# A change to a kernel

A Trainium2 kernel in raw Bass. Each change is traced through the code before it is run; then its result is given, and at the end why.

## The inputs

From the reference program:

~~~python
D_MODEL = 1024
BATCH = 1
SEQ = 512
DEPTH = 1
GRID_W = 64
CTX_LEN = 256
RET_HEADS = 4
RET_DK = 128
RET_DV = 128
RET_CHUNK = 128
GLA_HEADS = 4
GLA_DK = 64
GLA_DV = 128
GLA_RANK = 16
GLA_TAU = 16.0
GLA_CHUNK = 64
RET_WIDTH = RET_HEADS * RET_DV
GLA_WIDTH = GLA_HEADS * GLA_DV
D_MIX = RET_WIDTH + GLA_WIDTH
D_FF = 2816
N_MOD = 9
ROPE_BASE = 10000.0
EPS = 1e-6
IN_WIDTHS = (RET_HEADS * RET_DK, RET_HEADS * RET_DK, RET_WIDTH, RET_WIDTH,
             GLA_HEADS * GLA_DK, GLA_HEADS * GLA_DK, GLA_WIDTH, GLA_WIDTH, GLA_RANK, GLA_RANK)
IN_COLS = sum(IN_WIDTHS)
IN_SPLITS = tuple(int(v) for v in np.cumsum(IN_WIDTHS)[:-1])
N_ATTN_HEADS = 8
HEAD_DIM = 64
ATTN_WIDTH = N_ATTN_HEADS * HEAD_DIM
N_RG_BLOCKS = 8
RG_WIDTH = 512
RG_BLOCK = RG_WIDTH // N_RG_BLOCKS
MIX_WIDTH = ATTN_WIDTH + RG_WIDTH
IN_COLS_2 = 3 * ATTN_WIDTH + 2 * RG_WIDTH
DILATED_PATTERNS = ((128, 1), (512, 4), (2048, 16))
BAND_BLOCK = 64
ROPE_THETA = 10000.0
CONV_WIDTH = 4
RG_C = 8.0
def setup_inputs(seed=0):
    out = dict(first_inputs(seed))
    for name, value in second_inputs(seed + 1).items():
        if name != "x":
            out[name + "_2"] = value
    return out
def setup_inputs(seed=0):
    import zlib
    import numpy as np
    out = dict(_drawn_inputs(seed))
    spreads = {}
    factors = {'norm1_w': 5.843,
     'ret_norm_w': 6.61,
     'gla_norm_w': 6.976,
     'norm3_w': 6.271,
     'rg_a_b_2': 8.0,
     'rg_x_b_2': 8.0,
     'norm_cross_g_2': 8.0,
     'norm_mem_g_2': 6.988,
     'norm_mlp_g_2': 5.491}
    for name, (base, spread) in spreads.items():
        noise = np.random.default_rng([zlib.crc32(name.encode()), seed]).standard_normal(out[name].shape)
        drawn = base * np.exp(spread * noise) if base else spread * noise
        out[name] = jnp.asarray(drawn.astype(out[name].dtype))
    for name, factor in factors.items():
        out[name] = (out[name] * factor).astype(out[name].dtype)
    return out
~~~

## The kernel

This version passes the check below. Parts that the changes do not touch are left out, as marked.

~~~python
import math
from contextlib import ExitStack
import numpy as np
import concourse.bass as bass
from concourse import mybir
P = 128
D = 1024
KC = D // P
LAT, CTX = 512, 256
TOK = LAT + CTX
HALF = TOK // 2
DFF = 2816
FF = DFF // P
FF_GROUPS = (8, 8, 6)
assert sum(FF_GROUPS) == FF
DFF2 = 4096
NMOD = 9
# ... lines 18 to 20 left out
ADA_RING = 3
ADA_PE = 16
ADA_COLS = ADA_PE * P
# ... lines 24 to 42 stand in the diff
P_FFN1 = 0
P_WIN = P_FFN1 + N_FFN1
L1_OUTS = len(L1_SIZES) * KC
# ... lines 46 to 54 left out
VEC_WIDTHS = dict(norm1_w=8, norm2_w=8, norm3_w=8, final_norm_w=8, norm_mix_g_2=8, norm_cross_g_2=8, norm_mem_g_2=8,
                  norm_mlp_g_2=8, norm_final_g_2=8, ada_b=72, ret_norm_w=4, gla_norm_w=4, gla_gate_b_f=2,
                  gla_gate_b_b=2, conv_b_2=4, conv_w_2=16, rg_a_b_2=8, rg_x_b_2=8, rg_lambda_2=8)
VEC_AT, _n = {}, 0
for _k, _w in VEC_WIDTHS.items():
    VEC_AT[_k] = _n
    _n += _w
N_VEC = _n
# ... lines 63 to 92 left out
def build(nc, x_t, ctx_t, cond, ada_t, vecs, panels, lr_w, gate_w, decays, rope_grid, u_tab, level_masks, diag2, ident_h,
# ... lines 94 to 97 left out
    with ExitStack() as stack:
# ... lines 99 to 102 left out
        R_RAW, R_HI, R_LO, R_XL, R_XC, R_H, R_G = 0, 16 * KB, 32 * KB, 48 * KB, 64 * KB, 72 * KB, 120 * KB
        R_TMP, R_ADA, R_VEC = 168 * KB, 180 * KB, 202 * KB
# ... lines 105 to 114 left out
        g1_hi = at("g1_hi", 4 * TOK, R_G, f32r)
        g1_lo = at("g1_lo", 4 * TOK, R_G + 12 * KB, f32r)
        h32 = [at(f"h32_{kc}", TOK, R_G + (18 + 6 * (kc % 4) + 3 * (kc // 4)) * KB) for kc in range(KC)]
        t_hi = [at(f"t_hi{j}", 3 * HALF, R_G + 24 * KB + j * 4608, f32r) for j in range(4)]
        t_lo_at = [R_G + 42 * KB] + [R_MORE + j * 4608 for j in range(3)]
        t_lo = [at(f"t_lo{j}", 3 * HALF, t_lo_at[j], f32r) for j in range(4)]
        t32 = [at(f"t32_{j}", 3 * HALF, t_lo_at[j]) for j in range(4)]
# ... lines 122 to 126 left out
        prod = at("prod", 2 * TOK, R_TMP + 6 * KB)
# ... lines 128 to 135 left out
        mods = at("mods", 2 * NMOD * KC, R_VEC + 800)
        scales = at("scales", 5 * KC, R_VEC + 1408)
        gates = at("gates", 4 * KC, R_VEC + 1664)
# ... lines 139 to 237 left out
        ada_used = sem("ada_used")
# ... lines 239 to 243 left out
        act_chain, dve_chain = sem("act_chain"), sem("dve_chain")
        mods_ready = sem("mods_ready")
        silu_done, up_evac, ghi_done, g_ready, down_evac = (sem(n) for n in ("silu_done", "up_evac", "ghi_done", "g_ready", "down_evac"))
# ... lines 247 to 274 left out
        h32_done, t_sums, t_rounded, t_ready, t4_rounded, t4_ready = (
            sem(n) for n in ("h32_done", "t_sums", "t_rounded", "t_ready", "t4_rounded", "t4_ready"))
# ... lines 277 to 304 left out
        def vcol(name, j=0, n=1):
            return vec[:, VEC_AT[name] + j:VEC_AT[name] + j + n]
        def mod(row, part):
            c = (row * NMOD + part) * KC
            return mods[:, c:c + KC]
        class Norm:
            def __init__(self, n, T, A, B, last=False):
                self.n, self.T, self.A, self.B, self.last = n, T, A, B, last
                self.xn0 = {4: 3, 7: 4}.get(n, n) * KC
# ... lines 314 to 322 left out
        def md(row, part):
            return lambda kc: mods[:, (row * NMOD + part) * KC + kc:(row * NMOD + part) * KC + kc + 1]
        def vc(name):
            return lambda kc: vcol(name, kc)
        norms = [Norm(0, TOK, (sc(0), sc(1)), (md(0, 0), md(1, 0))),
                 Norm(1, TOK, (sc(2), sc(3)), (md(0, 3), md(1, 3))),
                 Norm(2, LAT, (sc(4),), (md(0, 6),)),
                 Norm(3, LAT, (vc("final_norm_w"),), None, True),
                 Norm(4, LAT, (sc(0),), None),
                 Norm(5, LAT, (vc("norm_cross_g_2"),), None),
                 Norm(6, LAT, (vc("norm_mlp_g_2"),), None),
                 Norm(7, LAT, (vc("norm_final_g_2"),), None, True)]
        H_BEFORE = [sum(8 for m in norms[:n] if not m.last) for n in range(9)]
        def hidden_groups():
            f, rows = 0, []
            f = FF
            for layer, (p0, T, sizes, gated) in ((1, (P_FFN2, LAT, FF_GROUPS, True)), (2, (P_MLP, LAT, (8,) * 4, False))):
                p, o = p0, L1_OUTS + (KC, 6 * KC)[layer - 1]
                for n, g in enumerate(sizes):
# ... lines 342 to 348 left out
        squares = [prod[:, 0:TOK], act_a[:, TOK:2 * TOK]]
        def ada_rows(k):
            return 2 * min(k, ADA_BOTH) + max(k - ADA_BOTH, 0)
# ... lines 352 to 362 stand in the diff
            return 4 * (m % 2) + 1
        def bank_y(m):
            return 4 * (m % 2) + 2
        def bank_z(m):
            return 4 * (m % 2) + 3
        def raw_block(m, row, half):
            c = (pair_panel(m) + row) % RING * PANEL + half * 512
# ... lines 370 to 381 left out
        def outputs_of(A):
            return (o_hi, o_lo) if A is SELF else (co_hi, co_lo)
        def attention_items(heads, q, k, v, dk, keys, n0, p0, s0):
            return dict(heads=heads, q=q, k=k, v=v, dk=dk, keys=keys, n0=n0, h0=p0, s0=s0, n=heads * LT)
# ... lines 386 to 391 left out
        def prob_cols(A, hd):
            if A is SELF:
# ... lines 394 to 397 left out
        def item(A, n):
            if A is SELF:
# ... lines 400 to 406 left out
        WIN_BANK = {n: 2 * (first % RING) for n, (_, first, _) in enumerate(WIN)}
# ... lines 408 to 417 left out
        def _(sp):
# ... lines 419 to 435 left out
            def ada_load(k):
                j = (k - ADA_PE) % ADA_RING
                if k >= ADA_PE + ADA_RING:
                    sp.wait_ge(ada_used, ada_rows(k - ADA_RING + 1))
                sp.dma_start(ada_w[:, j * D:(j + 1) * D], ada_t[k]).then_inc(ada_ready[j], 16)
            def first_panel(p):
                s = p % RING
# ... lines 443 to 452 stand in the diff
                    ada_load(k)
                late = [k for k in ADA_OF[st] if k - ADA_RING in ADA_OF[st]]
                for k in ADA_OF[st]:
                    if k not in late:
                        ada_load(k)
# ... lines 458 to 467 left out
        def _(pool):
# ... lines 469 to 494 left out
            def low_operand(m, j):
                if j < 6:
                    pool.wait_ge(s_hi, 6 * m + j + 1)
                else:
                    pool.wait_ge(hi_done, pair_panel(m) + 2)
# ... lines 500 to 505 left out
            low_part(1, 1)
            pool.wait_ge(h_ready, KC)
# ... lines 508 to 514 stand in the diff
                    low_part(d, L1_DOWN[n] + d)
            with pool.Fori(P_WIN // RING, P_WOUT // RING) as i:
                for s in range(RING):
# ... lines 518 to 527 left out
        def _(act):
            chain = [0]
            def link(ins):
                chain[0] += 1
                ins.then_inc(act_chain, 1)
                act.wait_ge(act_chain, chain[0])
            def round_panel(s, turn, p_done=None):
                act.wait_ge(raw_ready[s], turn * 16)
                if p_done is not None:
# ... lines 537 to 539 left out
            def round_ahead(p0, i, c):
                q = p0 + c + 2
                round_panel(q % RING, i + (q // RING + 1), i * RING + (q - RING))
            def square(m, kc):
                if m.n == 0:
                    act.wait_ge(x_loaded, 32)
                else:
                    act.wait_ge(down_evac, x_final(m.n) + kc + 1)
# ... lines 548 to 553 left out
            def scaled_hi(m, kc):
                act.wait_ge(down_evac, x_final(m.n) + kc + 1)
# ... lines 556 to 560 left out
            def square_both(kc):
# ... lines 562 to 564 left out
                plain, scaled = (act_a[:, 0:LAT], prod[:, TOK:TOK + LAT]) if kc == 0 else (a[:, 0:LAT] for a in squares)
                act.activation(plain, x, ACT.Square).then_inc(sq_ready, 1)
                act.activation(scaled, x, ACT.Square, scale=vcol("final_norm_w", kc)).then_inc(sq_ready, 1)
# ... lines 568 to 573 left out
            def memory_hi():
                for kc in range(KC):
                    act.activation(h_hi[:, KC * LAT + kc * CTX:KC * LAT + (kc + 1) * CTX], x_ctx[:, kc * CTX:(kc + 1) * CTX], ACT.Copy,
                                   scale=vcol("norm_mem_g_2", kc)).then_inc(mem_hi, 1)
# ... lines 578 to 583 left out
            def norm(m):
# ... lines 585 to 594 left out
                for kc in range(KC):
                    act.wait_ge(xn_ready, m.xn0 + kc + 1)
                    b = (kc % 2) * TOK
                    for j, (_, n, c0, _) in enumerate(m.segs()):
                        o = h_hi[:, m.at(kc, c0):m.at(kc, c0) + n]
                        if m.B is None:
                            ins = act.activation(o, prod[:, b + c0:b + c0 + n], ACT.Copy)
                        else:
                            ins = act.activation(o, prod[:, b + c0:b + c0 + n], ACT.Identity, bias=m.B[j](kc))
                    ins.then_inc(hhi_done, 1)
                    if m.n == 0:
                        for j, (_, n, c0, _) in enumerate(m.segs()):
                            ins = act.activation(h32[kc][:, c0:c0 + n], prod[:, b + c0:b + c0 + n], ACT.Identity, bias=m.B[j](kc))
# ... lines 608 to 610 left out
            def hidden_up(G):
# ... lines 612 to 614 left out
                def hidden(i, early=False):
                    for u in range(f_per):
# ... lines 617 to 622 left out
                        if not G["gated"]:
                            act.wait_ge(up_evac, f + 3)
                            act.activation(prod[:, b:b + T], act_a[:, b:b + T], ACT.Square)
                            act.activation(g_hi[:, ds(fo, T)], act_a[:, b:b + T], ACT.Square).then_inc(ghi_done, 1)
                            continue
                        act.wait_ge(panel_done, done(G["p_up"] + i * RING + u * per_f))
                        act.wait_ge(up_evac, f + 1)
# ... lines 630 to 632 left out
                        act.wait_ge(up_evac, f + 3)
                        act.activation(g_hi[:, ds(fo, T)], prod[:, b:b + T], ACT.Copy).then_inc(ghi_done, 1)
# ... lines 635 to 639 left out
            def first_rounded(f):
                act.wait_ge(panel_done, done(2 * f))
                act.wait_ge(up_evac, f + 2)
                act.activation(columns_of(act_a, 0, TOK), outputs(4 * (f % 2), TOK), ACT.Silu).then_inc(silu_done, 1)
# ... lines 644 to 662 stand in the diff
                else:
                    act.wait_ge(panel_done, done(p - 1))
                ins = act.activation(half_slot(whi, j), operand(m, j), ACT.Copy)
                if j < 6:
                    ins.then_inc(s_hi, 1)
                else:
                    ins.then_inc(hi_done, 2)
            def round_next(m, j):
                if not last_pair(m):
                    round_operand(m + 1, j)
                    return
                d = {1: 0, 3: 1, 5: 2, 6: 3}.get(j)
                if d is not None:
                    q = L1_DOWN[pair_group(m)] + d
                    round_panel(q % RING, q // RING + 1)
            def pair_products(m):
# ... lines 679 to 695 left out
                round_next(m, 4)
                act.wait_ge(prod_done, 6 * m + 6)
                round_next(m, 5)
# ... lines 699 to 705 stand in the diff
                act.activation(g1_hi[:, c + HALF:c + TOK], v, ACT.Copy).then_inc(ghi_done, 1)
            def first_layer():
                for f in range(L1_SIZES[0]):
                    first_rounded(f)
                act.wait_ge(panel_done, done(L1_DOWN[0] - 1))
                for e in range(2):
                    act.activation(late_halves(h_hi, e), t4[e][:, :].rearrange("p (k n) -> p k n", k=2), ACT.Copy).then_inc(t4_rounded, 1)
# ... lines 713 to 723 stand in the diff
                for o in range(2, KC):
                    square(norms[1], o)
            def hidden_down(G):
# ... lines 727 to 732 left out
            def outputs_and_squares(p0, m):
# ... lines 734 to 737 left out
                for o in range(KC):
                    q = p0 + o + 2
# ... lines 740 to 763 left out
            def gate_step(n):
# ... lines 765 to 769 left out
                elif 2 <= n < 6:
# ... lines 771 to 774 left out
                    for b in range(2):
                        ins = act.activation(gate_y[:, b * HALF:(b + 1) * HALF], bank(1 + 4 * hp + 2 * b, HALF), ACT.Identity,
                                             bias=vcol(("gla_gate_b_f", "gla_gate_b_b")[d], hp))
# ... lines 778 to 781 left out
            def round_for(p0, p1, first, n_p):
                for q in range(p0 + first + (2 if first == 0 else 3), min(p0 + first + n_p + 3, p1 + 2)):
# ... lines 784 to 1034 left out
            def merged(A, c):
                act.wait_ge(a_values, 2 * c + 2 if A is SELF else A["h0"] + c + 1)
# ... lines 1037 to 1126 left out
        def _(dve):
            chain = [0]
            def link(ins):
                chain[0] += 1
                ins.then_inc(dve_chain, 1)
                dve.wait_ge(dve_chain, chain[0])
            def ada_products(k, w, rows, rows_done):
                for r in range(rows):
                    dve.wait_ge(ada_used, rows_done + r)
                    dve.scalar_tensor_tensor(out=ada_prod[:, :], in0=w, scalar=1.0, in1=cond_b[:, r * D:(r + 1) * D], op0=ALU.mult,
                                             op1=ALU.mult, accum_out=mods[:, r * NMOD * KC + k:r * NMOD * KC + k + 1]).then_inc(ada_used, 1)
            def ada_chunk(k):
                s = (k - ADA_PE) % ADA_RING
                dve.wait_ge(ada_ready[s], ((k - ADA_PE) // ADA_RING + 1) * 16)
                ada_products(k, ada_w[:, s * D:(s + 1) * D], 2 if k < ADA_BOTH else 1, ada_rows(k))
            def add_bias(parts, rows):
                n = (parts[1] - parts[0]) * KC
                for r in range(rows):
                    c = (r * NMOD + parts[0]) * KC
                    link(dve.tensor_tensor(mods[:, c:c + n], mods[:, c:c + n], vcol("ada_b", parts[0] * KC, n), ALU.add))
            def norm_scale(j, row, part, w):
                link(dve.scalar_tensor_tensor(scales[:, j * KC:(j + 1) * KC], mod(row, part), 1.0, vcol(w, 0, KC), ALU.add, ALU.mult))
            def add_squares(m, kc):
                if kc == KC - 1 and m.apart:
                    dve.sem_inc(sum_done, 1)
                    return
                dve.wait_ge(sq_ready, m.n * KC + kc + 1)
                if kc >= 2:
                    dve.wait_ge(sum_done, m.n * (KC - 1) + kc - 1)
                dve.tensor_tensor(act_a[:, 0:m.T], act_a[:, 0:m.T], squares[kc % 2][:, 0:m.T], ALU.add).then_inc(sum_done, 1)
            def add_both(kc):
# ... lines 1158 to 1161 left out
                dve.tensor_tensor(prod[:, TOK:TOK + LAT], prod[:, TOK:TOK + LAT], squares[1][:, 0:LAT], ALU.add).then_inc(sum_done, 1)
# ... lines 1163 to 1184 left out
            def norm(m):
# ... lines 1186 to 1188 left out
                for kc in range(KC + 1):
                    if kc < KC:
# ... lines 1191 to 1193 left out
                        for j, (xs, n, c0, _) in enumerate(m.segs()):
                            o = xs[:, kc * n:(kc + 1) * n] if m.last else prod[:, b + c0:b + c0 + n]
# ... lines 1196 to 1198 left out
                    if kc > 0 and not m.last:
# ... lines 1200 to 1203 left out
                        for j, (_, n, c0, _) in enumerate(m.segs()):
                            sl = slice(m.at(k, c0), m.at(k, c0) + n)
                            src = prod[:, b + c0:b + c0 + n]
                            if m.B is None:
# ... lines 1208 to 1213 left out
            def mix_weights():
                dve.tensor_tensor(scales[:, 0:KC], vcol("final_norm_w", 0, KC), vcol("norm_mix_g_2", 0, KC), ALU.mult)
# ... lines 1216 to 1219 left out
            def memory_lo():
                for kc in range(KC):
                    dve.wait_ge(mem_hi, kc + 1)
                    sl, src = slice(KC * LAT + kc * CTX, KC * LAT + (kc + 1) * CTX), x_ctx[:, kc * CTX:(kc + 1) * CTX]
                    ins = dve.scalar_tensor_tensor(h_lo[:, sl], src, vcol("norm_mem_g_2", kc), h_hi[:, sl].bitcast(f32), ALU.mult, ALU.subtract)
# ... lines 1225 to 1228 left out
            def final_rows():
                dve.wait_ge(rstd_ready, 5)
                for kc in range(KC):
                    x = x_lat[:, kc * LAT:(kc + 1) * LAT]
                    dve.scalar_tensor_tensor(x, x, vcol("final_norm_w", kc), bank(3), ALU.mult, ALU.mult).then_inc(xn_ready, 1)
            def hidden_up(G):
# ... lines 1235 to 1237 left out
                with dve.Fori(0, G["g"] // f_per) as i:
                    for u in range(f_per):
# ... lines 1240 to 1245 left out
                        if G["gated"]:
                            dve.tensor_tensor(columns_of(prod, b, T), columns_of(act_a, b, T), outputs(4 * u + 2, T), ALU.mult).then_inc(up_evac, 1)
                        else:
                            dve.scalar_tensor_tensor(act_a[:, b:b + T], outputs(2 * u, T), 0.0, r_rows[:, :], ALU.max, ALU.mult)\
                                .then_inc(up_evac, 1)
                        dve.wait_ge(ghi_done, f + 1)
                        fo = (i * f_per + u) * TOK
                        dve.tensor_tensor(g_lo[:, ds(fo, T)], prod[:, b:b + T], g_hi[:, ds(fo, T)].bitcast(f32), ALU.subtract)\
# ... lines 1254 to 1262 stand in the diff
                    link(dve.tensor_tensor(d1, b1[:, HALF:TOK], b1[:, 0:HALF], ALU.subtract))
                    dve.tensor_tensor(d3, b2[:, HALF:TOK], b1[:, HALF:TOK], ALU.subtract)
                    link(dve.tensor_tensor(d2, b2[:, HALF:TOK], d1, ALU.subtract))
                    dve.tensor_tensor(d4, b2[:, 0:HALF], d2, ALU.subtract).then_inc(t_sums, 1)
            def token_low(j):
                dve.wait_ge(t_rounded, j + 1)
                dve.tensor_tensor(t_lo[j][:, :], t32[j][:, :], t_hi[j][:, :].bitcast(f32), ALU.subtract).then_inc(t_ready, 1)
            def first_output(f):
                dve.wait_ge(panel_done, done(2 * f + 1))
                dve.wait_ge(silu_done, f + 1)
                dve.tensor_tensor(columns_of(prod, 0, TOK), columns_of(act_a, 0, TOK), outputs(4 * (f % 2) + 2, TOK), ALU.mult).then_inc(up_evac, 1)
                dve.wait_ge(ghi_done, f + 1)
                sl = slice(f * TOK, (f + 1) * TOK)
                dve.tensor_tensor(g1_lo[:, sl], prod[:, 0:TOK], g1_hi[:, sl].bitcast(f32), ALU.subtract).then_inc(g_ready, 1)
            def weight_sums(m, part):
                a11, a12, a21, a22 = (raw_block(m, r, c) for r, c in ((0, 0), (0, 1), (1, 0), (1, 1)))
                if part == 0:
                    p = pair_panel(m)
# ... lines 1281 to 1286 left out
                elif part == 1:
                    dve.wait_ge(s_lo, 6 * m + 1)
                    dve.wait_ge(s_made, 4 * m + 2)
                    dve.tensor_tensor(a11, a21, a11, ALU.subtract).then_inc(s_made, 1)
                else:
                    dve.wait_ge(s_lo, 6 * m + 4)
# ... lines 1293 to 1299 stand in the diff
                dve.tensor_tensor(v, v, up_b[:, HALF:TOK], ALU.mult).then_inc(up_evac, 1)
                dve.wait_ge(g1_rounded, m + 1)
                dve.tensor_tensor(g1_lo[:, c:c + HALF], x, g1_hi[:, c:c + HALF].bitcast(f32), ALU.subtract)
                dve.wait_ge(ghi_done, f + 1)
                dve.tensor_tensor(g1_lo[:, c + HALF:c + TOK], v, g1_hi[:, c + HALF:c + TOK].bitcast(f32), ALU.subtract).then_inc(g_ready, 1)
# ... lines 1305 to 1315 left out
            def first_down(n, o):
                c, q = o % RING, L1_DOWN[n] + o // 2
                if o % 2 == 0:
                    dve.wait_ge(out_half, 4 * n + o // 2 + 1)
                else:
                    dve.wait_ge(panel_done, done(q))
                dve.wait_ge(down_evac, n * KC + o + 1)
# ... lines 1323 to 1330 stand in the diff
                for d in range(4):
                    if ada[d] is not None:
                        ada_chunk(ada[d])
                    if d == 1 and nxt is not None:
                        weight_sums(nxt, 1)
                    if d == 3 and nxt is not None:
# ... lines 1337 to 1370 stand in the diff
                        .then_inc(t4_ready, 1)
# ... lines 1372 to 1380 stand in the diff
                        for k in ada[:1]:
                            ada_chunk(k)
                        if not last_pair(m):
                            weight_sums(m + 1, 1)
# ... lines 1385 to 1391 stand in the diff
                def output(o, c):
                    dve.wait_ge(panel_done, done(G["p_down"] + o))
                    dve.wait_ge(down_evac, G["o0"] + o + 1)
                    if G["gated"]:
                        ins = add(x_lat[:, ds(o * LAT, LAT)], bank(2 * c), gates[:, ds(o + 3 * KC, 1)])
# ... lines 1397 to 1399 left out
                    ins.then_inc(down_evac, 1)
# ... lines 1401 to 1404 left out
                if G["last"]:
                    for o in range(KC):
# ... lines 1407 to 1409 left out
                        elif o:
                            add_squares(norms[(3, 7)[G["layer"] - 1]], o)
# ... lines 1412 to 1433 left out
            def residual(p0, o0, gate, m):
                for o in range(KC):
                    dve.wait_ge(panel_done, done(p0 + o))
                    dve.wait_ge(down_evac, o0 + o + 1)
                    dst = x_lat[:, o * LAT:(o + 1) * LAT]
                    if gate is None:
                        ins = dve.tensor_tensor(dst, bank(2 * (o % RING)), dst, ALU.add)
                    else:
                        ins = dve.scalar_tensor_tensor(dst, bank(2 * (o % RING)), gates[:, gate * KC + o:gate * KC + o + 1], dst, ALU.mult, ALU.add)
                    ins.then_inc(down_evac, 1)
                    if m.late:
                        dve.wait_ge(down_evac, x_final(m.n) + o + 1)
                        scaled_lo(m, o)
                    if o:
                        add_squares(m, o)
            def head_norm_step(j, t):
# ... lines 1450 to 1453 left out
                elif t == 3:
# ... lines 1455 to 1719 left out
            def attention(A):
# ... lines 1721 to 1723 left out
                for n in range(A["n"] + 1):
# ... lines 1725 to 1747 left out
                    if A is SELF and n % 8 == 6 and n >= 16:
                        low_output(A, n // 8 - 2)
                    if A is CROSS and n % LT == LT - 1 and n >= LT:
                        low_output(A, n // LT - 1)
                for c in range(2 if A is SELF else HEADS - 1, HEADS):
# ... lines 1753 to 1758 left out
            def rg_convolution(c):
                dve.wait_ge(win2_evac, c + 1)
                u_in, o = ru[:, c * LAT:(c + 1) * LAT], uc[:, c * LAT:(c + 1) * LAT]
                w = [vcol("conv_w_2", 4 * k + c) for k in range(4)]
                link(dve.tensor_scalar(o, u_in, w[2], vcol("conv_b_2", c), ALU.mult, ALU.add))
# ... lines 1764 to 1795 left out
            dve.sem_inc(up_evac, 2)
            dve.sem_inc(g_ready, 2)
            dve.sem_inc(down_evac, KC)
# ... lines 1799 to 1801 left out
            dve.sem_inc(ada_used, 2 * ADA_PE)
            for kc in range(1, KC):
                add_squares(norms[0], kc)
            token_factors(norms[0])
            dve.wait_ge(ada_mods, 1)
            for r in range(2):
                c = r * NMOD * KC
                src = bank(4).rearrange("p (q j x) -> p j q x", q=4, j=ADA_TILES)[:, :, :, r]
                link(dve.tensor_tensor(mods[:, c:c + ADA_PE].rearrange("p (j q) -> p j q", q=4), src,
                                       vcol("ada_b", 0, ADA_PE).rearrange("p (j q) -> p j q", q=4), ALU.add))
            norm_scale(0, 0, 1, "norm1_w")
# ... lines 1813 to 1826 stand in the diff
            gla()
            residual(P_WOUT, L1_OUTS, 2, norms[2])
            norm(norms[2])
            mix_weights()
            for G in GROUPS[0:3]:
# ... lines 1832 to 1838 left out
                elif G["n"] == 1:
# ... lines 1840 to 1849 left out
            for c in range(RING):
                dve.wait_ge(panel_done, done(P_CO + c))
                for o in (2 * c, 2 * c + 1):
                    dve.wait_ge(down_evac, L1_OUTS + 5 * KC + o + 1)
                    dst = x_lat[:, o * LAT:(o + 1) * LAT]
                    dve.tensor_tensor(dst, bank(o), dst, ALU.add).then_inc(down_evac, 1)
                for o in (2 * c, 2 * c + 1):
                    dve.wait_ge(down_evac, x_final(6) + o + 1)
                    scaled_lo(norms[6], o)
                for o in (2 * c, 2 * c + 1):
                    if o:
                        add_squares(norms[6], o)
# ... lines 1862 to 1868 left out
        def _(pe):
# ... lines 1870 to 1873 left out
            def panel_product(s, banks, act_hi, act_lo, cols, n_k=KC, ready=None, off=0, at_=h_at):
                for kc in range(n_k):
                    if ready is not None:
# ... lines 1877 to 1879 left out
                    for j, (wt, a) in enumerate(order):
# ... lines 1881 to 1884 left out
            def first_pair(p0, banks, h_base, cols, at_=h_at, hi=h_hi, lo=h_lo, late=None):
                for c in range(2):
                    pe.wait_ge(lo_done, p0 + c + 1)
# ... lines 1888 to 1963 left out
            def rounded_first(s, cols, at_):
                pe.wait_ge(hi_done, s + 1)
                for part, (wt, acts) in enumerate(((whi, (h_hi, h_lo)), (wlo, (h_hi,)))):
                    if part:
                        pe.wait_ge(lo_done, s + 1)
                    for kc in range(KC):
                        w = slice(s * PANEL + kc * P, s * PANEL + (kc + 1) * P)
                        for j, a in enumerate(acts):
# ... lines 1972 to 1975 left out
            def first_product(m, j):
                p = pair_panel(m)
# ... lines 1978 to 1982 left out
                for kc in range(4):
                    w = slice(j * 512 + kc * P, j * 512 + (kc + 1) * P)
                    if j in (1, 2, 4):
                        q = {4: 0, 1: 1, 2: 2}[j] * HALF
                        a_hi, a_lo = (t[kc][:, q:q + HALF] for t in (t_hi, t_lo))
# ... lines 1988 to 1990 left out
                    for e, (wt, a) in enumerate(((whi, a_hi), (whi, a_lo), (wlo, a_hi))):
# ... lines 1992 to 1994 left out
                    ins.then_inc(prod_done, 1)
                else:
# ... lines 1997 to 2004 stand in the diff
                    pe.wait_ge(t_ready, 4)
                first_product(m, 0)
# ... lines 2007 to 2017 left out
            def first_down(n):
                g, f_end = L1_SIZES[n], sum(L1_SIZES[:n + 1])
                def chunk(d, e, kc):
                    w = slice(d * PANEL + e * 512 + kc * P, d * PANEL + e * 512 + (kc + 1) * P)
                    for j, (wt, a) in enumerate(((whi, g1_hi), (whi, g1_lo), (wlo, g1_hi))):
# ... lines 2023 to 2026 left out
                for d in range(4):
                    pe.wait_ge(lo_done, L1_DOWN[n] + d + 1)
# ... lines 2029 to 2037 left out
                    if d > 1:
                        pe.wait_ge(down_evac, KC + n * KC + 2 * (d - 2) + 2)
# ... lines 2040 to 2046 left out
            def first_layer():
# ... lines 2048 to 2050 left out
                for p in range(3, L1_DOWN[0]):
                    pe.wait_ge(lo_done, p + 1)
                    if p % 2 == 0:
                        pe.wait_ge(up_evac, p // 2 + 1)
# ... lines 2055 to 2061 stand in the diff
                cols = halves(G["T"])
                at_ = h_at
                per_f = 2 if G["gated"] else 1
                f_per = RING // per_f
                def panel(i, s):
                    u = s // per_f
                    if s % per_f == 0:
                        pe.wait_ge(up_evac, G["f0"] + i * f_per + u + 1)
                        pe.wait_ge(down_evac, G["o0"] + KC - (2 if u == 0 else 0))
                    pe.wait_ge(lo_done, G["p_up"] + i * RING + s + 1)
                    panel_product(s, 2 * s, h_hi, h_lo, cols, at_=at_).then_inc(panel_done, 1)
                if G["n"] == 0:
                    if G["layer"] == 2:
                        pe.wait_ge(down_evac, x_final(6) + 3)
# ... lines 2076 to 2084 left out
            def hidden_down(G):
                cols = halves(G["T"])
                f_end = G["f0"] + G["g"] + 2
                with pe.Fori(0, KC // RING) as i:
                    for c in range(RING):
                        pe.wait_ge(up_evac, f_end - (1 if c < 2 else 0))
                        pe.wait_ge(down_evac, G["o0"] + i * RING + c + RING + 1)
# ... lines 2092 to 2111 left out
            def gate_step(n):
                if n == 1:
                    pe.wait_ge(lr_lo_done, 1)
                    for kc in range(KC):
                        w = slice(kc * LR_COLS, (kc + 1) * LR_COLS)
                        for j, (wt, a) in enumerate(((lr_hi, h_hi), (lr_hi, h_lo), (lr_lo, h_hi))):
# ... lines 2118 to 2121 left out
                elif 2 <= n < 6:
# ... lines 2123 to 2281 left out
            def input_projection2():
                pe.wait_ge(down_evac, x_final(4) + 6)
# ... lines 2284 to 2310 left out
            def scores(A, n):
# ... lines 2312 to 2315 left out
                if n >= 4:
                    pe.wait_ge(a_max if A is SELF else a_exp, A["n0"] + n - 3)
# ... lines 2318 to 2377 left out
            def cross_queries():
                pe.wait_ge(down_evac, x_final(5) + 6)
# ... lines 2380 to 2391 left out
            def residual(p0, o0, a_hi, a_lo, n_k, ready):
                with pe.Fori(0, KC // RING) as i:
                    for c in range(RING):
                        pe.wait_ge(down_evac, o0 + i * RING + c + RING + 1)
                        pe.wait_ge(lo_done, p0 + i * RING + c + 1)
# ... lines 2397 to 2584 left out
~~~

## The check

Each version is built for the chip and then run in the instruction-level simulator with its race detector on. The run must end, and the outputs must be finite and agree with the reference within bounds. A version can fail by a data race, a semaphore race, a deadlock, NaN or inf, wrong values, a read of memory that it has not written, or a refusal by the build. The simulator fills memory that was never written with NaN and refuses most reads of bytes that still belong to an earlier tile. The race detector takes semaphore waits and drains, with what follows from them, as order. Queue order serves between TensorE's matmuls and transposes, except in the row-tile case below; on another engine it does not order a compute instruction's write after an earlier compute instruction's read, whatever the distance. It also counts as data races, when nothing orders them, two engines on one PSUM bank and 32-partition quadrant, reads included; two matmuls from different row tiles of one tiling mode into one bank and quadrant; and two Pool instructions in which different Q7 cores both read or both write the same 16 partitions, the cores being counted from each operand's start partition. A wait on an engine's compute instruction covers its earlier compute instructions. Most reads of SBUF or PSUM bytes last written under another tensor's name are refused, padding included.

## Change 1, to the kernel above

~~~diff
--- before.py
+++ after.py
@@ -24,19 +24,20 @@
 ADA_TILES = ADA_COLS // 512
 ADA_BOTH = 40
 N_FFN = sum(2 * g + KC for g in FF_GROUPS)
-L1_SIZES = (4, 4, 4, 4, 4, 2)
+L1_SIZES = (4, 4, 4, 4, 2, 4)
 assert sum(L1_SIZES) == FF
-L1_UP = [12 * n for n in range(len(L1_SIZES))]
-L1_DOWN = [12 * n + 2 * g for n, g in enumerate(L1_SIZES)]
+L1_UP = [sum(2 * g + 4 for g in L1_SIZES[:n]) for n in range(len(L1_SIZES))]
+L1_DOWN = [L1_UP[n] + 2 * g for n, g in enumerate(L1_SIZES)]
+PAIR0 = [sum(L1_SIZES[1:n]) for n in range(len(L1_SIZES))]
 N_FFN1 = L1_DOWN[-1] + 4
 PAIRS = FF - L1_SIZES[0]
 STAGES = [("f", f) for f in range(L1_SIZES[0])] + [("d", 0)]
 for _n in range(1, len(L1_SIZES)):
-    STAGES += [("m", 4 * (_n - 1) + _u) for _u in range(L1_SIZES[_n])] + [("d", _n)]
+    STAGES += [("m", PAIR0[_n] + _u) for _u in range(L1_SIZES[_n])] + [("d", _n)]
 ADA_OF = {}
 _k = ADA_PE
 for _s in STAGES:
-    _c = 2 if _s[0] == "f" or _s[0] == "m" and _s[1] < 16 else 4 if _s[0] == "d" and 1 <= _s[1] <= 4 else 0
+    _c = 2 if _s[0] != "d" else 4 if 1 <= _s[1] <= 3 else 0
     ADA_OF[_s] = list(range(_k, _k + _c))
     _k += _c
 assert _k == NMOD * KC
@@ -352,11 +353,13 @@
         def x_final(n):
             return L1_OUTS + {1: 0, 2: 1, 3: 4, 4: 4, 5: 5, 6: 6, 7: 10}[n] * KC
         def pair_group(m):
-            return 1 + m // 4
+            return max(n for n in range(1, len(L1_SIZES)) if PAIR0[n] <= m)
+        def pair_unit(m):
+            return m - PAIR0[pair_group(m)]
         def pair_panel(m):
-            return L1_UP[pair_group(m)] + 2 * (m % 4)
+            return L1_UP[pair_group(m)] + 2 * pair_unit(m)
         def last_pair(m):
-            return m % 4 == L1_SIZES[pair_group(m)] - 1
+            return pair_unit(m) == L1_SIZES[pair_group(m)] - 1
         def bank_x(m):
             return 4 * (m % 2)
         def bank_v(m):
@@ -443,10 +446,19 @@
                 if p >= RING:
                     sp.wait_ge(lo_done, p - RING + 1)
                     sp.dma_start(raw[:, s * PANEL:(s + 1) * PANEL], panels[p]).then_inc(raw_ready[s], 16)
+            for p in range(2 * L1_SIZES[0]):
+                first_panel(p)
+                for k in {3: (0, 1, 2), 5: (3, 4), 7: (5, 6)}.get(p, ()):
+                    ada_load(ADA_PE + k)
+            first_panel(L1_DOWN[0])
+            first_panel(L1_DOWN[0] + 1)
+            ada_load(ADA_PE + 7)
+            first_panel(L1_DOWN[0] + 2)
+            first_panel(L1_DOWN[0] + 3)
             late = []
-            for st in STAGES:
+            for st in STAGES[L1_SIZES[0] + 1:]:
                 kind, n = st
-                p0 = 2 * n if kind == "f" else L1_DOWN[n] if kind == "d" else pair_panel(n)
+                p0 = L1_DOWN[n] if kind == "d" else pair_panel(n)
                 for p in range(p0, p0 + (4 if kind == "d" else 2)):
                     first_panel(p)
                 for k in late:
@@ -508,7 +520,7 @@
             for p in range(2, L1_UP[1]):
                 low_part(p % RING, p)
             for n in range(1, len(L1_SIZES)):
-                for m in range(4 * (n - 1), 4 * (n - 1) + L1_SIZES[n]):
+                for m in range(PAIR0[n], PAIR0[n] + L1_SIZES[n]):
                     for j in range(7):
                         low_operand(m, j)
                 for d in range(4):
@@ -644,19 +656,19 @@
                 for c in range(2):
                     q = 2 * f + 4 + c
                     round_panel(q % RING, q // RING + 1, q - RING)
+                act.wait_ge(up_evac, f + 3)
+                act.activation(g1_hi[:, f * TOK:(f + 1) * TOK], prod[:, 0:TOK], ACT.Copy).then_inc(ghi_done, 1)
                 if f == 0:
                     act.wait_ge(t_sums, 4)
                     for j in range(4):
                         act.activation(t_hi[j][:, :], t32[j][:, :], ACT.Copy).then_inc(t_rounded, 1)
-                act.wait_ge(up_evac, f + 3)
-                act.activation(g1_hi[:, f * TOK:(f + 1) * TOK], prod[:, 0:TOK], ACT.Copy).then_inc(ghi_done, 1)
             def round_operand(m, j):
                 p = pair_panel(m)
                 if j in (0, 5):
                     act.wait_ge(raw_ready[(p + (j > 0)) % RING], (p // RING + 1) * 16)
                 elif j != 3:
                     act.wait_ge(s_made, 4 * m + {1: 1, 4: 2, 2: 3, 6: 4}[j])
-                if m % 4 == 0:
+                if pair_unit(m) == 0:
                     act.wait_ge(panel_done, done(p - 4 + j // 2))
                 elif j < 6:
                     act.wait_ge(prod_done, 6 * (m - 1) + j + 1)
@@ -699,7 +711,7 @@
                 act.wait_ge(panel_done, done(pair_panel(m) + 1))
                 act.activation(v, v, ACT.Silu).then_inc(silu_done, 1)
                 round_next(m, 6)
-                c = m % 4 * TOK
+                c = pair_unit(m) * TOK
                 act.wait_ge(p1_made, m + 1)
                 act.activation(g1_hi[:, c:c + HALF], x, ACT.Copy).then_inc(g1_rounded, 1)
                 act.wait_ge(up_evac, L1_SIZES[0] + m + 3)
@@ -713,11 +725,11 @@
                 for j in range(7):
                     round_operand(0, j)
                 for n in range(1, len(L1_SIZES)):
-                    for m in range(4 * (n - 1), 4 * (n - 1) + L1_SIZES[n]):
+                    for m in range(PAIR0[n], PAIR0[n] + L1_SIZES[n]):
                         pair_products(m)
                     if n + 1 < len(L1_SIZES):
                         for j in range(7):
-                            round_operand(4 * n, j)
+                            round_operand(PAIR0[n + 1], j)
                 for c in range(2):
                     round_panel((P_WIN + c) % RING, (P_WIN + c) // RING + 1, P_WIN + c - RING)
                     square(norms[1], c)
@@ -1254,9 +1266,9 @@
                             .then_inc(g_ready, 1)
             def add(dst, src, gate):
                 return dve.scalar_tensor_tensor(dst, src, gate, dst, ALU.mult, ALU.add)
-            def token_differences():
+            def token_differences(j0, j1):
                 dve.wait_ge(h32_done, KC)
-                for j in range(4):
+                for j in range(j0, j1):
                     b1, b2 = h32[j], h32[j + 4]
                     d1, d3, d2 = (t32[j][:, q * HALF:(q + 1) * HALF] for q in range(3))
                     d4 = t4[j // 2][:, j % 2 * HALF:(j % 2 + 1) * HALF]
@@ -1293,7 +1305,7 @@
                     dve.wait_ge(s_made, 4 * m + 3)
                     dve.tensor_tensor(a12, a12, a11, ALU.subtract).then_inc(s_made, 1)
             def pair_tail(m):
-                c = m % 4 * TOK
+                c = pair_unit(m) * TOK
                 x, v = bank(bank_x(m), HALF), bank(bank_v(m), HALF)
                 f = L1_SIZES[0] + m
                 dve.wait_ge(silu_done, f + 1)
@@ -1323,8 +1335,17 @@
                 add(x_lat[:, o * LAT:o * LAT + HALF], bank(2 * c, HALF), gates[:, o:o + 1])
                 add(x_lat[:, o * LAT + HALF:(o + 1) * LAT], bank(2 * c + 1, LAT - HALF), gates[:, o:o + 1])
                 add(x_ctx[:, o * CTX:(o + 1) * CTX], bank(2 * c + 1, CTX, LAT - HALF), gates[:, o + KC:o + KC + 1]).then_inc(down_evac, 1)
+            def second_norm_vectors():
+                dve.wait_ge(ada_used, ada_rows(NMOD * KC))
+                add_bias((3, 9), 1)
+                link(dve.tensor_tensor(mods[:, 72 + 24:72 + 40], mods[:, 72 + 24:72 + 40], vcol("ada_b", 24, 16), ALU.add))
+                norm_scale(2, 0, 4, "norm2_w")
+                norm_scale(3, 1, 4, "norm2_w")
+                norm_scale(4, 0, 7, "norm3_w")
+                link(dve.tensor_copy(gates[:, 2 * KC:3 * KC], mod(0, 5)))
+                link(dve.tensor_scalar(gates[:, 3 * KC:4 * KC], mod(0, 8), 0.5, None, ALU.mult))
             def group_outputs(n):
-                nxt = 4 * n if n + 1 < len(L1_SIZES) else None
+                nxt = PAIR0[n + 1] if n + 1 < len(L1_SIZES) else None
                 ada = ADA_OF["d", n] + [None] * 4
                 if nxt is not None:
                     weight_sums(nxt, 0)
@@ -1337,34 +1358,36 @@
                         weight_sums(nxt, 2)
                     for o in (2 * d, 2 * d + 1):
                         first_down(n, o)
-                        if n + 1 == len(L1_SIZES) and o:
-                            add_squares(norms[1], o)
+                        if nxt is None and o > 1:
+                            add_squares(norms[1], o - 1)
+                    if nxt is None and d == 1:
+                        second_norm_vectors()
+                if nxt is None:
+                    add_squares(norms[1], KC - 1)
             def first_layer():
-                token_differences()
+                a = ADA_PE
+                token_differences(0, 2)
                 dve.wait_ge(cond_ready, 1)
-                for f in range(L1_SIZES[0]):
-                    a, b = ADA_OF["f", f]
-                    ada_chunk(a)
-                    if f == 0:
-                        first_output(f)
-                        ada_chunk(b)
-                        token_low(0)
-                        token_low(1)
-                    elif f == 1:
-                        first_output(f)
-                        ada_chunk(b)
-                        token_low(2)
-                        token_low(3)
-                    elif f == 2:
-                        ada_chunk(b)
-                        first_output(f)
-                    else:
-                        ada_chunk(b)
-                        dve.wait_ge(ada_used, ada_rows(24))
-                        add_bias((2, 3), 2)
-                        for r in range(2):
-                            link(dve.tensor_scalar(gates[:, r * KC:(r + 1) * KC], mod(r, 2), 0.5, None, ALU.mult))
-                        first_output(f)
+                ada_chunk(a)
+                first_output(0)
+                token_differences(2, 4)
+                ada_chunk(a + 1)
+                token_low(0)
+                ada_chunk(a + 2)
+                first_output(1)
+                token_low(1)
+                ada_chunk(a + 3)
+                token_low(2)
+                ada_chunk(a + 4)
+                first_output(2)
+                token_low(3)
+                for k in range(5, 8):
+                    ada_chunk(a + k)
+                dve.wait_ge(ada_used, ada_rows(24))
+                add_bias((2, 3), 2)
+                for r in range(2):
+                    link(dve.tensor_scalar(gates[:, r * KC:(r + 1) * KC], mod(r, 2), 0.5, None, ALU.mult))
+                first_output(3)
                 for e in range(2):
                     dve.wait_ge(t4_rounded, e + 1)
                     dve.tensor_tensor(late_halves(h_lo, e), t4[e][:, :].rearrange("p (k n) -> p k n", k=2), late_halves(h_hi, e).bitcast(f32), ALU.subtract)\
@@ -1372,9 +1395,9 @@
                 dve.wait_ge(t4_ready, 2)
                 group_outputs(0)
                 for n in range(1, len(L1_SIZES)):
-                    for m in range(4 * (n - 1), 4 * (n - 1) + L1_SIZES[n]):
+                    for m in range(PAIR0[n], PAIR0[n] + L1_SIZES[n]):
                         ada = ADA_OF["m", m]
-                        if m % 4:
+                        if pair_unit(m):
                             pair_tail(m - 1)
                         if not last_pair(m):
                             weight_sums(m + 1, 0)
@@ -1385,7 +1408,7 @@
                         for k in ada[1:]:
                             ada_chunk(k)
                         pair_sums_of(m)
-                    pair_tail(4 * (n - 1) + L1_SIZES[n] - 1)
+                    pair_tail(PAIR0[n] + L1_SIZES[n] - 1)
                     group_outputs(n)
             def hidden_down(G):
                 T = G["T"]
@@ -1813,14 +1836,6 @@
             norm_scale(1, 1, 1, "norm1_w")
             norm(norms[0])
             first_layer()
-            dve.wait_ge(ada_used, ada_rows(NMOD * KC))
-            add_bias((3, 9), 1)
-            link(dve.tensor_tensor(mods[:, 72 + 24:72 + 40], mods[:, 72 + 24:72 + 40], vcol("ada_b", 24, 16), ALU.add))
-            norm_scale(2, 0, 4, "norm2_w")
-            norm_scale(3, 1, 4, "norm2_w")
-            norm_scale(4, 0, 7, "norm3_w")
-            link(dve.tensor_copy(gates[:, 2 * KC:3 * KC], mod(0, 5)))
-            link(dve.tensor_scalar(gates[:, 3 * KC:4 * KC], mod(0, 8), 0.5, None, ALU.mult))
             norm(norms[1])
             input_projection()
             retention()
@@ -1997,8 +2012,8 @@
                     ins.then_inc(panel_done, 2)
             def first_products(m):
                 n = pair_group(m)
-                if m % 4 < 2:
-                    pe.wait_ge(down_evac, KC * n + (6 if m % 4 == 0 else 8))
+                if pair_unit(m) < 2:
+                    pe.wait_ge(down_evac, KC * n + (6 if pair_unit(m) == 0 else 8))
                 else:
                     pe.wait_ge(g_ready, L1_SIZES[0] + m - 2 + 3)
                 if m == 0:
@@ -2055,7 +2070,7 @@
                     panel_product(p % RING, 2 * (p % RING), h_hi, h_lo, cols, at_=hidden_at).then_inc(panel_done, 1)
                 first_down(0)
                 for n in range(1, len(L1_SIZES)):
-                    for m in range(4 * (n - 1), 4 * (n - 1) + L1_SIZES[n]):
+                    for m in range(PAIR0[n], PAIR0[n] + L1_SIZES[n]):
                         first_products(m)
                     first_down(n)
             def hidden_up(G, h_base):
~~~

### Trace

1. The diff, hunk by hunk.
- Constants: `L1_SIZES` becomes (4,4,4,4,2,4), with changes to `L1_UP`, `L1_DOWN`, `PAIR0`, `STAGES` and `ADA_OF`.
- Pair helpers: `pair_group`, `pair_unit`, `pair_panel`, `last_pair`.
- SP: an unrolled load order for stages f0 to f3 and d0, touching `raw`, `ada_w`, `raw_ready`, `ada_ready`.
- Pool, PE: loop bounds and `pair_unit`.
- Act: the `g1_hi` copy moves ahead of the `t_hi` rounding at f=0. Group indices change.
- DVE: `token_differences(j0, j1)` is split, `ada_chunk`, `token_low` and `first_output` are reordered, squares lag by one output, and the second norm's vectors move into the last `group_outputs` at d=1.

2. Indices. `L1_UP` = 0,12,24,36,48,56 and `L1_DOWN` = 8,20,32,44,52,64. `N_FFN1` = 68, as it was. All are multiples of four, so with the four-slot ring every group keeps its slots. `PAIR0` = 0,0,4,8,12,14. `max(...)` gives group 4 for m=12,13 and group 5 for m=14..17. `last_pair(13)` is 1 == 2-1 and `last_pair(17)` is 3 == 4-1. Each group starts at even m, so `bank_x` starts at bank 0 as before.

3. Ada count. f: 4×2=8; m: 18×2=36; d1..d3: 12. 16+56=72 = `NMOD * KC`, so the assert holds. `ADA_OF["d", 4]` is empty, and `+ [None] * 4` keeps `ada[d]` in range.

4. Can SP block the first stages? SP loads panels 0..3, then chunks 16, 17, 18, which do not wait. After panels 4, 5, load 19 waits for `ada_rows(17)` = 34 (chunk 16), and load 20 waits for 36 (chunk 17). Chunk 17 follows `first_output(0)` on DVE. That output needs `ghi_done` 1. Act reaches it after rounding panels 4 and 5, both loaded already.
Load 21 waits for 38 (chunk 18, before `first_output(1)`). Load 22 waits for 40 (chunk 19, after it). `first_output(1)` needs the rounding of panels 6, 7, which were issued before load 21. Panels 8, 9 serve `first_output(2)`, and chunks 19, 20 precede it. Load 23 waits for 42 (chunk 20), and panels 10, 11 follow, in time for `first_rounded(3)`. No cycle. Each `ada_ready` slot has one load in flight, because its reload waits for the use of the previous chunk.

5. Later SP stages. `STAGES[L1_SIZES[0] + 1:]` starts at ("m",0). Loads 24, 25 wait for chunks 21, 22, done before `first_output(3)`. In a middle pair, the second load waits for the first chunk of the previous ada-bearing stage, so panels of m+1 arrive before `weight_sums(m + 1, 0)` needs them. d3's fourth chunk is `late`, issued with m12 after its panels. m14..m17 now load two each. The second load at m17 waits for m16's first chunk, which DVE computes without panels of d5. This closes.

6. Act's moved copy. At f=0 Act now signals `ghi_done` before `act.wait_ge(t_sums, 4)`. The fourth `t_sums` now comes from `token_differences(2, 4)`, after `first_output(0)`, which itself waits for `ghi_done` 1. With the copy first there is no cycle. `token_low(0)` follows all four differences and waits `t_rounded` 1.

7. Does `first_output(0)` destroy an `h32` still to be read? `g1_hi` is `R_G`+0..12 KB and `g1_lo` is +12..24 KB. `h32` kc=0,4 take +18..24 KB; kc=1,5,2,6,3,7 take +24..42 KB. Output 0 writes +12..15 and output 1 writes +15..18: no overlap. Output 2 writes +18..21 over `h32[0]`, and output 3 writes over `h32[4]`. Those reads precede `t_sums`. Act waits `t_sums` 4 before `ghi_done` 2, and output 2 waits `ghi_done` 3. Ordered. `t_hi` over +24..42 KB is written only after `t_sums` 4, hence after h32[2], [6], [3], [7] are read.

8. DVE reuse of `prod`. Queue order does not serve for a write after a read. Between `first_output(0)` and `(1)` stand the `link` waits of `token_differences(2, 4)` and the `ada_used` waits. A chunk's second row waits for its first row, issued after the output, which covers the `g1_lo` read of `prod`. Between 1 and 2 stand chunks 19, 20. Between 2 and 3 stand chunks 21..23 and links. Act's read of `prod` is covered by `ghi_done`, waited for inside each output.

9. Bias of part 2: `ada_rows(24)` = 48, chunks 16..23 all issued; gates 0..2·KC are then linked before `group_outputs(0)`. Closed.

10. Two-pair group in the middle. For m=14, p=56 and `round_operand` waits `done(52 + j // 2)`, exactly `L1_DOWN[4]`. PE waits `down_evac` 8·5+6 = 46: the initial 8, 32 of groups 0..3 and 6 of group 4, so banks 0..3 are evacuated. m=15 waits 48 for banks 4..7. m=16 waits `g_ready` 4+16-2+3 = 21 = 2+19, i.e. m=14's tail, whose banks it reuses. `g1` slot 0 is rewritten by m=14 after Act's waits on the down panels of group 4; slots 2 and 3 were last read by group 3. `first_down` takes `g` and `f_end` from `L1_SIZES`. The host's packing of `panels` is left out, as are `pair_sums_of` and parts of the products.

11. Lagged squares. DVE adds 1..6 after outputs 2..7, then 7: each once, in order. Does Act's square 3, reusing the buffer of 1, get held for ever? Add 1 follows `first_down(5, 2)`, which needs PE and earlier evacuations but no later square. `down_evac` for output o is 8+40+o+1 = `x_final(1)`+o+1. No cycle.

12. Vectors moved to d=1 of group 5. `ada_rows(72)` = 112; chunks 70, 71 were issued in m=17's stage, so DVE does not wait on itself. It writes mods 24..71 and 96..111, scales 2..4 and gates 16..31. `first_down` reads gates 0..15, and norm 0 read mods of part 0 and scales 0, 1. No overlap. Every dependent result is linked.

13. Did the removed block give order needed by `norm(norms[1])`? Its input `x_lat` comes from `first_down(5, 7)`. Act's square 7 waits for that `down_evac`. The norm's opening waits are left out, but `residual` followed directly by `norm(norms[2])` shows the same sequence with no links in between. Add 7, or the wait that replaces it, follows add 6 through `sum_done`.

14. Weighing. No fault appears in the printed lines. The riskiest new access is `first_output(2)` overwriting `h32[0]` after the split differences; `dve.wait_ge(ghi_done, f + 1)` behind Act's `t_sums` wait closes it. The riskiest wait is Act's `t_sums` 4, freed by the earlier `ghi_done`. What remains open is whether left-out code, the host packing above all, still assumes four pairs per group before the last. The forecast is a pass.

Verdict before the run: it passes the check (chance of passing: 84 in 100).

### Result

The version passed the check. It also gave the right result on a Trainium2 chip.

## Why change 1 passed

A near version failed with a data race:

~~~text
RaceCondition: Single-core race (core 0)
READ(h32_2_62) without proper synchronization with prior op WRITE(t_hi1_69) which is Activation instruction #65, but this READ is only synchronized with Activation instructions through #63.
Prior Instruction I-1074 : ACT Activation out=[dt.float32r@t_hi1_69_set:[[1152, 128], [1, 1152]]] in=[dt.float32@t32_1_77_set:[[1152, 128], [1, 1152]], 0, 1, 0] func=ActivationFunctionType.Copy  update:S[t_rounded]++1
[cut]
~~~

From that version to this one:

~~~diff
--- before.py
+++ after.py
@@ -659,7 +659,7 @@
                 act.wait_ge(up_evac, f + 3)
                 act.activation(g1_hi[:, f * TOK:(f + 1) * TOK], prod[:, 0:TOK], ACT.Copy).then_inc(ghi_done, 1)
-                if f < 2:
-                    act.wait_ge(t_sums, 2 * f + 2)
-                    for j in (2 * f, 2 * f + 1):
+                if f == 0:
+                    act.wait_ge(t_sums, 4)
+                    for j in range(4):
                         act.activation(t_hi[j][:, :], t32[j][:, :], ACT.Copy).then_inc(t_rounded, 1)
             def round_operand(m, j):
~~~

The place most easily broken is the split of `token_differences`: its second half now runs after `first_output(0)`, while the rounded sums go into bytes that still hold tokens. `t_hi[1]` starts at `R_G + 24 * KB + 4608`, so it covers +28.5 to 33 KB. `h32[2]` lies at +30 to 33 KB, and DVE reads it only in `token_differences(2, 4)`.

`act.wait_ge(t_sums, 4)` keeps this right. The fourth sum signal comes after every read of `h32`, and all four `t_hi` writes stand behind it.

The near version waited for `2 * f + 2`, that is 2 at f=0, then wrote `t_hi[0]` and `t_hi[1]`. Its message names that pair: the read of `h32_2` against Activation #65 writing `t_hi1`, ordered only through #63. `t_hi[0]`, at +24 to 28.5 KB, meets only `h32[1]` and `h32[5]`, both read before the second signal.

The waits and layout come from the code, the missing order from the message. The wait for all four sums cannot hang, because the `g1_hi` copy and its `ghi_done` now precede it, so `first_output(0)` can finish before the remaining differences.

The trace in hindsight. Step 7 decided it: "written only after `t_sums` 4, hence after h32[2]" is the order that the near version lacked, and step 6 closed the wait cycle.

Step 5 has one false general claim, "waits for the first chunk of the previous ada-bearing stage". At m4 the previous such stage is d1, with chunks 32 to 35; load 37 waits for `ada_rows(35)`, which is chunk 34, the third. The pair still gets its panels, since that chunk belongs to `group_outputs(1)`.

Step 13 is wrong about the other form of add 7. Where `m.apart` holds, `add_squares` replaces it with `dve.sem_inc(sum_done, 1)` and returns; that is no wait, and it does not follow add 6 through `sum_done`. Only the real add 7 waits for add 6.

Steps 10 and 13 rested partly on left-out lines: the panel packing, `pair_sums_of` and the norm's opening waits. The pass settles those doubts for the simulator, and the chip result shows right values there.

To carry over. When a producer loop is split so that part of it runs later, compute the byte ranges of every buffer laid over its inputs, and check that each overwriting engine waits for the last read of those bytes, not just for the sums it consumes.
